# A change to a kernel

A Trainium2 kernel in Tile. Each change is traced through the code before it is run; then its result is given, and at the end why.

## The inputs

From the reference program:

~~~python
D_MODEL = 1024
BATCH = 1
SEQ = 512
DEPTH = 2
DEC_BATCH = 8
DEC_SEQ = 8
PAST_LEN = 4096
PAGE_SIZE = 128
N_MIXERS = 4
ALPHA = (2 * DEPTH) ** 0.25
BETA = (8 * DEPTH) ** -0.25
LN_EPS = 1e-5
RMS_EPS = 1e-5
S5_WIDTH = D_MODEL
S5_GROUP = 16
S5_GROUPS = S5_WIDTH // S5_GROUP
S5_STATE = 64
POOL_WIDTH = D_MODEL
POOL_WINDOWS = (2, 4, 8, 16)
POOL_GROUP = POOL_WIDTH // len(POOL_WINDOWS)
POOL_BUF = max(POOL_WINDOWS) - 1
CMLP_WIDTH = D_MODEL
CMLP_CHUNK = 128
CMLP_HEADS = 4
CMLP_HEAD_DIM = CMLP_WIDTH // CMLP_HEADS
SSD_INNER = 2 * D_MODEL
SSD_HEAD_DIM = 64
SSD_HEADS = SSD_INNER // SSD_HEAD_DIM
SSD_STATE = 128
SSD_GROUPS = 4
SSD_CONV = 4
SSD_CHUNK = 128
SSD_CONV_DIM = SSD_INNER + 2 * SSD_GROUPS * SSD_STATE
SSD_PROJ = SSD_INNER + SSD_CONV_DIM + SSD_HEADS
PEER_HEADS = 8
PEER_NKEYS = 128
PEER_EXPERTS = PEER_NKEYS * PEER_NKEYS
PEER_TOPK = 16
PEER_QDIM = 256
PEER_HALF = PEER_QDIM // 2
PEER_BLOCK = 128
kernel_name = 'hybrid_s5_pool_gmlp_ssd_peer_step'
~~~

The reference program's inputs, by name, type and shape:

~~~text
x_prompt: float32 [1, 512, 1024]
x_sample: float32 [8, 8, 1024]
state_s5_re: float32 [8, 64, 64]
state_s5_im: float32 [8, 64, 64]
state_pool: float32 [8, 15, 1024]
state_ssd_conv: float32 [8, 3, 3072]
state_ssd: float32 [8, 32, 64, 128]
s5_w_in: float32 [1024, 1024]
s5_a_re: float32 [64, 64]
s5_a_im: float32 [64, 64]
s5_log_dt: float32 [64]
s5_b_re: float32 [64, 64, 16]
s5_b_im: float32 [64, 64, 16]
s5_c_re: float32 [64, 16, 64]
s5_c_im: float32 [64, 16, 64]
s5_d: float32 [1024]
s5_w_glu: float32 [1024, 1024]
s5_b_glu: float32 [1024]
s5_w_out: float32 [1024, 1024]
pool_w_in: float32 [1024, 1024]
pool_w_grp: float32 [4, 256, 256]
pool_scale: float32 [1024]
pool_w_out: float32 [1024, 1024]
cmlp_w_in: float32 [1024, 2048]
cmlp_b_in: float32 [2048]
cmlp_ln_g: float32 [1024]
cmlp_ln_b: float32 [1024]
cmlp_w_s: float32 [4, 128, 128]
cmlp_b_s: float32 [4, 128]
cmlp_w_out: float32 [1024, 1024]
ssd_w_in: float32 [1024, 5152]
ssd_conv_w: float32 [4, 3072]
ssd_conv_b: float32 [3072]
ssd_dt_bias: float32 [32]
ssd_a_log: float32 [32]
ssd_d: float32 [32]
ssd_norm_g: float32 [2048]
ssd_w_out: float32 [2048, 1024]
ln1_g: float32 [2, 1024]
ln1_b: float32 [2, 1024]
ln2_g: float32 [2, 1024]
ln2_b: float32 [2, 1024]
peer_w_q: float32 [2, 1024, 2048]
peer_keys: float32 [2, 8, 2, 128, 128]
peer_u: float32 [2, 16384, 1024]
peer_v: float32 [2, 16384, 1024]
~~~

## The kernel

This version passes the check below. Parts that the changes do not touch are left out, as marked.

~~~python
from contextlib import ExitStack
import numpy as np
import concourse.bass as bass
import concourse.tile as tile
from concourse import mybir
F32 = mybir.dt.float32
F32R = mybir.dt.float32r
F16 = mybir.dt.float16
I32 = mybir.dt.int32
U32 = mybir.dt.uint32
AF = mybir.ActivationFunctionType
OP = mybir.AluOpType
# ... lines 13 to 15 left out
D = 1024
KD = 8
SEQ = 512
NB = 8
TS = 64
NT = SEQ + TS
NC = 72
ND = 384
NX = 640
ALPHA = float(4.0 ** 0.25)
EPS = 1e-5
MAGIC = 12582912.0
GS = 16384.0
STEP = -1.0
# ... lines 30 to 36 stand in the diff
OFF = [0, 16, 24, 29, 33, 36, 38, 40] + list(range(42, 50))
class Weights:
    def __init__(self, k, pool, srcs):
        self.k, self.pool, self.srcs = k, pool, srcs
        self.raw, self.hl = {}, {}
        self.nl = self.nh = self.ns = self.nu = 0
    def load(self, n):
        while self.nl < min(n, len(self.srcs)):
# ... lines 45 to 49 left out
    def high(self, n):
        while self.nh < min(n, len(self.srcs)):
            self.load(self.nh + 1)
            nk = self.srcs[self.nh][1]
            h = self.pool.tile([128, KD, 128], F32R, name="wh", bufs=2)
            self.k.nc.scalar.activation(h[:, :nk], self.raw[self.nh], AF.Copy)
            self.hl[self.nh] = [h]
            self.nh += 1
    def split(self, n):
        self.high(n)
        while self.ns < min(n, len(self.srcs)):
            nk = self.srcs[self.ns][1]
            h, l = self.hl[self.ns][0], self.pool.tile([128, KD, 128], F32R, name="wl", bufs=2)
            e = self.k.nc.gpsimd if self.srcs[self.ns][2:] else self.k.nc.vector
            e.tensor_tensor(l[:, :nk], self.raw.pop(self.ns), h[:, :nk].bitcast(F32), op=OP.subtract)
            self.hl[self.ns].append(l)
            self.ns += 1
    def next(self, ahead=1):
        self.split(self.nu + 1)
        self.load(self.nu + 3)
        w = self.hl.pop(self.nu)
        self.nu += 1
        return w
    def next_raw(self):
        if self.nh > self.nu:
            return None
        self.load(self.nu + 3)
        w = self.raw.pop(self.nu)
        self.nu += 1
        self.nh = self.ns = self.nu
# ... lines 80 to 85 left out
class K:
    def __init__(self, tc, I, O, dbg=None):
        self.tc, self.nc, self.I, self.O, self.dbg = tc, tc.nc, I, O, dbg or {}
        self.st, self.pre = {}, []
    def mm(self, out, lhsT, rhs, start, stop):
        self.nc.tensor.matmul(out, lhsT, rhs, start=start, stop=stop)
    def split(self, h, l, src):
        self.nc.scalar.activation(h, src, AF.Copy)
        self.nc.vector.tensor_tensor(l, src, h.bitcast(F32), op=OP.subtract)
    def pool(self, st, name, **kw):
        kw = dict(bufs=1, side="right", reuse_waits="tile") | kw
        return st.enter_context(self.tc.tile_pool(name=name, **kw))
    def ps(self):
        return self.psa.tile([128, 512], F32, name="pa")
    def psB(self):
        return self.psb.tile([128, 512], F32, name="pb")
    def run(self):
        with ExitStack() as ctx:
# ... lines 104 to 113 left out
            for layer in range(2):
                if layer:
                    srcs += [(I["pw_in"][m], KD) for m in range(KD)] + [(I["w_grp"][m], 2) for m in range(KD)]
                srcs += [(I["w_q"][layer, c], KD, "pool") for c in range(16)] + [(I["U"][layer, a], KD) for a in ORDER]
# ... lines 118 to 120 left out
            for layer in range(2):
                self.s5() if layer == 0 else self.pool_mixer()
                self.peer(layer)
    def consts(self):
        nc, c = self.nc, self.const
        V, G = nc.vector, nc.gpsimd
        it = c.tile([128, 128], I32, name="it")
        G.iota(it, pattern=[[1, 128]], base=0, channel_multiplier=-1)
        self.ident = c.tile([128, 128], F32, name="ident")
        V.tensor_scalar(self.ident, it, 0.0, None, op0=OP.is_equal)
        self.fold = c.tile([128, 128], F32, name="fold")
        V.tensor_scalar(it, it, 63, None, op0=OP.bitwise_and)
        V.tensor_scalar(self.fold, it, 0.0, None, op0=OP.is_equal)
# ... lines 134 to 136 left out
    def route_consts(self, c):
        nc = self.nc
        V, G = nc.vector, nc.gpsimd
        it2 = c.tile([128, 16], I32, name="it2")
        G.iota(it2, pattern=[[1, 16]], base=0, channel_multiplier=0)
        self.off = c.tile([128, 2, 16], F16, name="off")
        for r in range(16):
            G.memset(self.off[:, 0, r:r + 1], float(OFF[r]))
            G.memset(self.off[:, 1, r:r + 1], float(OFF[r] - (OFF[r - 1] if r else 0)))
        self.iota16 = c.tile([128, 16], F16, name="iota16")
        V.tensor_copy(self.iota16, it2)
    def passthrough(self):
# ... lines 149 to 161 left out
        for b in range(NB):
            Q.dma_start(O["ssd_s"][b].rearrange("h p n -> (h p) n"), I["state_ssd"][b].rearrange("h p n -> (h p) n"))
            yield
    def proj(self, outs, w, xh, xl, nk=KD, k0=0, ks=None):
        h, l = w
        for k in ks or range(nk):
            for i, (a, b) in enumerate(((h, xh), (h, xl), (l, xh))):
                for o, sl in outs:
                    self.mm(o, a[:, k, :], b[:, k0 + k, sl], k == 0 and i == 0, k == nk - 1 and i == 2)
    def exp_(self, out, x, p, tag):
        V = self.nc.vector
        n = x.shape[1]
        m, r, q = (p.tile([128, n], F32, name=f"{tag}{i}") for i in range(3))
        ti = p.tile([128, n], I32, name=f"{tag}i")
        yield V.tensor_scalar(r, x, 88.0, -87.0, op0=OP.min, op1=OP.max)
        yield V.tensor_scalar(m, r, 1.4426950408889634, MAGIC, op0=OP.mult, op1=OP.add)
        yield V.tensor_scalar(m, m, MAGIC, None, op0=OP.subtract)
        yield V.scalar_tensor_tensor(r, m, -0.693359375, r, op0=OP.mult, op1=OP.add)
        V.tensor_scalar(ti, m, 127.0, None, op0=OP.add)
        yield V.scalar_tensor_tensor(r, m, 2.12194440e-4, r, op0=OP.mult, op1=OP.add)
        V.tensor_scalar(ti, ti, 23, None, op0=OP.logical_shift_left)
        yield V.tensor_scalar(q, r, 1.0 / 40320, None, op0=OP.mult)
        for f in (5040.0, 720.0, 120.0, 24.0, 6.0, 2.0, 1.0):
            yield V.scalar_tensor_tensor(q, q, 1.0 / f, r, op0=OP.add, op1=OP.mult)
        yield V.scalar_tensor_tensor(out, q, 1.0, ti.bitcast(F32), op0=OP.add, op1=OP.mult)
    def sincos(self, sn, cs, ang, p):
        V = self.nc.vector
        n = ang.shape[1]
        m, r, z, s, c = (p.tile([128, n], F32, name=f"sc{i}") for i in range(5))
        yield V.tensor_scalar(m, ang, 0.15915494309189535, MAGIC, op0=OP.mult, op1=OP.add)
        yield V.tensor_scalar(m, m, MAGIC, None, op0=OP.subtract)
# ... lines 193 to 195 left out
        yield V.tensor_scalar(r, r, 0.5, None, op0=OP.mult)
        yield V.tensor_tensor(z, r, r, op=OP.mult)
# ... lines 198 to 205 left out
        V.scalar_tensor_tensor(s, s, 1.0, r, op0=OP.add, op1=OP.mult)
        yield V.scalar_tensor_tensor(c, c, -0.5, z, op0=OP.add, op1=OP.mult)
        V.scalar_tensor_tensor(cs, s, -2.0, s, op0=OP.mult, op1=OP.mult)
        yield V.tensor_scalar(c, c, 1.0, None, op0=OP.add)
        V.tensor_scalar(cs, cs, 1.0, None, op0=OP.add)
        yield V.scalar_tensor_tensor(sn, s, 2.0, c, op0=OP.mult, op1=OP.mult)
    def s5(self):
        tc, nc, I, O = self.tc, self.nc, self.I, self.O
        V, G, A, S = nc.vector, nc.gpsimd, nc.scalar, nc.sync
# ... lines 215 to 217 left out
        p2 = self.pool(R2, "s5c")
# ... lines 219 to 245 left out
        def powered(E, jobs, a, b, last):
            def args(e, w):
                n, k = e.stop - e.start, len(range(9)[w])
                sh = [128, n, k, 16]
# ... lines 250 to 258 left out
        def params():
            dt, mag, ang, sn, cs, lad = (small(k) for k in ("dt", "mag", "ang", "sn", "cs", "lad"))
            den, t1, t2 = (small(k) for k in ("den", "t1", "t2"))
# ... lines 262 to 285 left out
            for b in (1, 2, 4):
                sh = [128, b, 64]
# ... lines 288 to 300 left out
            fr, fi, lm = sn, cs, mag
# ... lines 302 to 373 left out
        for _ in par:
            pass
        R2.close()
        p2 = self.pool(R2, "s5d")
# ... lines 378 to 420 left out
        for h in range(2):
            rows, e = slice(64 * h, 64 * h + 64), slice(32 * h, 32 * h + 32)
# ... lines 423 to 425 left out
        for b in (1, 2, 4):
            sh = [128, b, 32]
# ... lines 428 to 439 left out
        def steps(jobs):
            ws = []
# ... lines 442 to 480 left out
        for q in range(4):
# ... lines 482 to 486 left out
            for g4 in range(0, 16, 4):
                o = self.ps()
                for a in range(4):
                    for h in range(2):
                        rows = slice(64 * h, 64 * h + 64)
# ... lines 492 to 495 left out
        for g0 in range(0, 64, 8):
# ... lines 497 to 507 left out
            if g0 % 16 == 8:
                gs = slice(g0 - 8, g0 + 8)
# ... lines 510 to 515 left out
        for st in (R4, R3, R2, R1, R0):
            st.close()
        per = self.per = self.ctx.enter_context(tc.tile_pool(name="per", bufs=1, side="right", reuse_waits="tile"))
# ... lines 519 to 523 left out
        p5 = L1.enter_context(tc.tile_pool(name="s5f", bufs=1, reuse_waits="tile"))
        gH = p5.tile([128, KD, NT], F32R, name="gH"); gL = p5.tile([128, KD, NT], F32R, name="gL")
# ... lines 526 to 535 left out
        def states():
            hf = HF.rearrange("p a r g -> p (a r) g")
            for a0, n in ((0, 2), (2, 4), (6, 4), (10, 4), (14, 4)):
# ... lines 539 to 543 left out
                for a in range(n):
                    nm = "s5_re" if a % 2 == 0 else "s5_im"
# ... lines 546 to 548 left out
        def gate(m, o):
# ... lines 550 to 584 left out
        gate(*last)
        L1.close()
        L0.close()
        self.out_proj(0)
        R0.close()
    def out_load(self, wsrc, layer, p):
# ... lines 591 to 595 left out
        ln = self.ln_load("ln1", layer, *(p.tile([128, D], F32, name=n) for n in ("gain", "bias")))
        self.wo = part, parts, ln, {}, p
    def out_split(self, n, p):
        part, parts, ln, hl, _ = self.wo
        while len(hl) < min(n, 16):
# ... lines 601 to 605 left out
            if len(parts) < 16:
                parts.append(part(len(parts)))
    def out_proj(self, layer):
        nc, I = self.nc, self.I
        oH, oL = self.xH, self.xL
        st = ExitStack()
        p = self.pool(st, f"wo{layer}")
        part, parts, ln, hl, _ = self.wo
        def res(tt):
            for half in range(2):
                o = self.ps()
                for k in range(KD):
                    self.out_split(8 * half + k + 3, p)
                    h, l = hl[8 * half + k]
                    a, b = oH[:, k, 128 * tt:128 * tt + 128], oL[:, k, 128 * tt:128 * tt + 128]
                    self.mm(o, a, h, k == 0, False)
                    self.mm(o, a, l, False, False)
                    self.mm(o, b, h, False, k == KD - 1)
                xs = self.x[:, tt, 512 * half:512 * half + 512]
                yield nc.vector.scalar_tensor_tensor(xs, xs, ALPHA, o, op0=OP.mult, op1=OP.add)
                yield self.stats(tt, half, p)
        self.norms(res, ln, p, lambda tt: None, True, False)
        if f"x1_{layer}" in self.dbg:
            nc.sync.dma_start(self.dbg[f"x1_{layer}"], self.x)
        st.close()
    def ln_load(self, name, layer, gain, bias):
        nc, I = self.nc, self.I
        nc.sync.dma_start(gain, I[name + "_g"][layer:layer + 1, :].to_broadcast([128, D]))
        nc.sync.dma_start(bias, I[name + "_b"][layer:layer + 1, :].to_broadcast([128, D]))
        return gain, bias
    def stats(self, tt, half, p):
        if half == 0:
            self.st[tt] = p.tile([128, 2, 6], F32, name=f"st{tt}")
        self.nc.vector.bn_stats(self.st[tt][:, half, :], self.x[:, tt, 512 * half:512 * half + 512])
    def layer_norm(self, tt, ln, p):
        V = self.nc.vector
        x = self.x[:, tt, :]
        v = p.tile([128, 5], F32, name="rs", bufs=2)
        ve, y, t, mv = v[:, 0:1], v[:, 1:2], v[:, 2:3], v[:, 3:5]
        yield V.bn_aggr(mv, self.st.pop(tt))
        yield V.tensor_scalar(ve, mv[:, 1:2], EPS, -0.5, op0=OP.add, op1=OP.mult)
        yi = y.bitcast(I32)
        yield V.scalar_tensor_tensor(x, x, mv[:, 0:1], ln[0], op0=OP.subtract, op1=OP.mult)
        yield V.tensor_scalar(yi, ve.bitcast(I32), 1, None, op0=OP.arith_shift_right)
        yield V.tensor_scalar(yi, yi, -1, 0x1ef759df, op0=OP.mult, op1=OP.add)
        for _ in range(3):
            yield V.scalar_tensor_tensor(t, y, ve, y, op0=OP.mult, op1=OP.mult)
            yield V.scalar_tensor_tensor(y, t, 1.5, y, op0=OP.add, op1=OP.mult)
        yield V.scalar_tensor_tensor(x, x, y, ln[1], op0=OP.mult, op1=OP.add)
    def early(self):
        w, o = self.W.next(), self.ps()
        self.proj([(o[:, :ND], slice(0, ND))], w, self.xH, self.xL)
        self.pre.append((w, o))
        if len(self.pre) == 1:
            self.W.ahead()
    def projected(self, n):
        if self.pre:
            w, o = self.pre.pop(0)
            outs = [(self.ps()[:, :NT - ND], slice(ND, NT))]
            self.proj(outs, w, self.xH, self.xL)
            outs.insert(0, (o[:, :ND], slice(0, ND)))
        else:
            outs = [(self.ps()[:, :b - a], slice(a, b)) for a, b in ((0, n), (n, NT))]
            self.proj(outs, self.W.next(), self.xH, self.xL)
        return outs
    def norms(self, res, ln, p, then, transposed, beside):
        run = {}
        def rest(tt):
            yield from self.layer_norm(tt, ln, p)
            then(tt)
            if transposed:
                yield from self.transpose_x(tt)
        for _ in res(0):
            pass
        for tt in range(5):
            a, b = rest(tt), res(tt + 1) if tt < 4 else iter(())
            c = run.pop(tt - 1, iter(()))
            for i, _ in enumerate(a):
                if beside:
                    next(b, None)
                if i in (0, 5, 7):
                    next(c, None)
                if i == 11:
                    break
            for _ in b:
                pass
            for _ in c:
                pass
            if transposed and tt > 2:
                self.early()
            run[tt] = a
        for _ in run[4]:
            pass
    def transpose_x(self, tt):
        cols = slice(128 * tt, 128 * tt + 128)
        q = []
        for k0 in (0, 4):
            q.append(self.psB())
            for k in range(4):
                self.nc.tensor.transpose(q[-1][:, 128 * k:128 * k + 128], self.x[:, tt, 128 * (k0 + k):128 * (k0 + k) + 128], self.ident)
            self.nc.scalar.activation(self.xH[:, k0:k0 + 4, cols], q[-1].rearrange("p (k t) -> p k t", k=4), AF.Copy)
        yield
        for k0, o in zip((0, 4), q):
            h = self.xH[:, k0:k0 + 4, cols]
            yield self.nc.vector.tensor_tensor(self.xL[:, k0:k0 + 4, cols], o.rearrange("p (k t) -> p k t", k=4), h.bitcast(F32), op=OP.subtract)
    def pool_mixer(self):
        tc, nc, I, O = self.tc, self.nc, self.I, self.O
        V, G, A, S = nc.vector, nc.gpsimd, nc.scalar, nc.sync
        st, st2 = ExitStack(), ExitStack()
        po_ = self.pool(st, "pmo")
        oH, oL = self.xH, self.xL
        sc = po_.tile([128, KD], F32, name="sc")
        S.dma_start(sc, I["pool_scale"])
        p = self.pool(st2, "pm")
        cp = p.tile([128, KD, 16 + SEQ], F32, name="cp")
        cs = p.tile([128, KD, NB, 24], F32, name="cs")
        sp = p.tile([128, KD, NB, 15], F32, name="sp")
# ... lines 723 to 725 left out
        S.dma_start(O["pool_s"][:, 0:7, :], I["state_pool"][:, 8:15, :])
        G.memset(cp[:, :, :16], 0.0)
        G.memset(cs[:, :, :, 0:1], 0.0)
        G.tensor_copy(cs[:, :, :, 1:16], sp)
        cf = p.tile([128, 16], F32, name="cf")
        rc = p.tile([128, 4, 16], F32, name="rc")
        V.tensor_copy(cf, ci)
        for g in range(4):
# ... lines 734 to 741 stand in the diff
                cur = src
# ... lines 743 to 756 stand in the diff
                w_ = n if buf is cp else TS
                sp_ = pH[:, ms, dst0:dst0 + w_], pL[:, ms, dst0:dst0 + w_], po
                out.append(lambda sp_=sp_: self.split(*sp_))
            return out
        late = []
        for m in range(KD):
            outs = self.projected(ND)
            self.W.ahead()
            (a, _), (b, _) = outs
            A.activation(cp[:, m, 16:16 + ND], a, AF.Copy)
            A.activation(cp[:, m, 16 + ND:], b[:, :SEQ - ND], AF.Copy)
# ... lines 768 to 774 stand in the diff
                for h in range(2):
                    o = self.ps()
                    for a in range(4):
                        m = 4 * h + a
                        t = cp[:, m, SEQ:]
                        if sample:
                            t = p.tile([128, TS], F32, name="rt", bufs=2)
                            G.tensor_copy(t.rearrange("p (b t) -> p b t", b=NB), cs[:, m, :, 16:])
                        nc.tensor.transpose(o[:n, 128 * a:128 * a + 128], t, self.ident)
                    A.activation(row[:n, 512 * h:512 * h + 512], o[:n, :], AF.Copy)
                if not sample:
                    S.dma_start(O["pool_p"][0], row[1:16, :])
                else:
                    for b in range(NB):
                        S.dma_start(O["pool_s"][b, 7:15, :], row[8 * b:8 * b + 8, :])
# ... lines 790 to 796 stand in the diff
            if m == 6:
                rows()
                self.out_split(WS[1], po_)
            w = self.W.next()
            o = [self.ps(), self.ps()]
            self.proj([(o[0], slice(0, SEQ)), (o[1][:, :TS], slice(SEQ, NT))], w, pH, pL, nk=2, k0=2 * (m // 2))
            self.W.ahead()
            s_ = sc[:, m:m + 1]
            A.activation(oH[:, m, :SEQ], o[0], AF.Copy, scale=s_)
            V.scalar_tensor_tensor(oL[:, m, :SEQ], o[0], s_, oH[:, m, :SEQ].bitcast(F32), op0=OP.mult, op1=OP.subtract)
            o2 = o[1][:, None, :TS].to_broadcast([128, 2, TS])
            h2, l2 = (t[:, m, SEQ:].rearrange("p (r t) -> p r t", r=2) for t in (oH, oL))
            A.activation(h2, o2, AF.Copy, scale=s_)
            V.scalar_tensor_tensor(l2, o2, s_, h2.bitcast(F32), op0=OP.mult, op1=OP.subtract)
        st2.close()
        self.out_proj(1)
        st.close()
# ... lines 814 to 825 stand in the diff
        xT = p2.tile([128, KD, ND], F32, name="xT")
        G.tensor_tensor(xT, self.xH[:, :, :ND].bitcast(F32), self.xL[:, :, :ND].bitcast(F32), op=OP.add)
        pr = self.pool(rk, "pr")
        it = pr.tile([128, 128], I32, name="it")
# ... lines 830 to 837 stand in the diff
        def kload(q):
            kraw[q] = pq.tile([128, 4, 128], F32, name="kraw", bufs=2)
            S.dma_start(kraw[q], I["keysT"][layer][:, 4 * q:4 * q + 4])
        def ksplit(q):
            h = pq.tile([128, 4, 128], F32R, name="kH", bufs=2); l = pq.tile([128, 4, 128], F32R, name="kL", bufs=2)
            self.split(h, l, kraw[q])
            khl[q] = (h, l)
        kload(0)
        kload(1)
        def scores(c, qH, qL):
            o = [self.psB(), self.psB()]
            kH, kL = khl[c // 4]
            sc = pq.tile([128, 5, 128], F32, name="sc", bufs=3)
            for tt in range(5):
                ts = slice(128 * tt, 128 * tt + 128)
                d = o[tt // 4][:, 128 * (tt % 4):128 * (tt % 4) + 128]
                for i, (a, b) in enumerate(((qH, kH), (qH, kL), (qL, kH))):
                    self.mm(d, a[:, ts], b[:, c % 4, :], i == 0, i == 2)
            A.activation(sc[:, :4].rearrange("p a b -> p (a b)"), o[0], AF.Copy)
# ... lines 857 to 863 stand in the diff
            self.W.ahead()
            if c % 4 == 0:
                ksplit(c // 4)
                if c // 4 + 2 < 4:
                    kload(c // 4 + 2)
            if layer == 0:
                next(self.pt, None)
            if prev:
                s_ = (c - 1, scores(c - 1, *prev))
            qH = pq.tile([128, NX], F32R, name="qH", bufs=2); qL = pq.tile([128, NX], F32R, name="qL", bufs=2)
            for o, cols in outs:
                n = min(SEQ, cols.stop) - cols.start
                self.split(qH[:, cols.start:cols.start + n], qL[:, cols.start:cols.start + n], o[:, :n])
                if cols.stop > SEQ:
                    self.split(*(t[:, SEQ:].rearrange("p (r t) -> p r t", r=2) for t in (qH, qL)),
# ... lines 879 to 893 stand in the diff
                a0 = a // NA * NA
                S.dma_start(t.rearrange("p k a t -> p k (a t)"), GD[:, :, a0:a0 + NA, :].rearrange("k b a t -> b k (a t)"))
                Gt[a // NA] = t
            return Gt[a // NA][:, :, a % NA, :]
        def vload(n):
            if n < 128 and n not in vraw:
                t = pv[0].tile([128, D], F32, name="vr", bufs=3)
                S.dma_start(t, I[f"peer_v{layer}"][128 * n:128 * n + 128, :])
# ... lines 902 to 915 stand in the diff
        def spill():
            n, o = last
            g = p2.tile([128, ND], F32, name="g", bufs=3)
            A.activation(g, o[:, :ND], AF.Gelu_apprx_tanh)
            A.dma_start(SD[ORDER[n]], g)
        while not done or NP < NPL:
            credit += CR[len(pv)]
            o = self.psB()
            w = self.W.next_raw()
            if w is None:
                self.proj([(o[:, :ND], slice(0, ND))], self.W.next(), self.xH, self.xL)
            else:
                for k in range(KD):
                    self.mm(o[:, :ND], w[:, k, :], xT[:, k, :], k == 0, k == KD - 1)
# ... lines 930 to 933 left out
            if self.gready:
                gcredit += GC[len(pv)]
            while gcredit >= 1:
                next(gs, None)
                gcredit -= 1
                credit -= 1.25
                pulled += 1
            while credit > 0 and not done:
                c = next(bg, None)
                if c is None:
# ... lines 944 to 950 left out
        print('NP', NP, pulled)
        before = pulled
        rt.close()
        pe = self.pool(ct, "pe")
        pe2.append(self.pool(ct, "pe2"))
        gtile(0)
        ab = [self.ps() for _ in range(6)]
        spilled = set(ORDER[:NP])
        seq = [("s" if a in spilled else "f", a) for a in range(128)]
        sraw, vhl = {}, {}
        def gload(n):
            if n < 128 and seq[n][0] == "s" and seq[n][1] not in sraw:
                g = pe2[0].tile([128, ND], F32, name="gs", bufs=2)
                S.dma_start(g, SD[seq[n][1]])
                sraw[seq[n][1]] = g
        def vsplit(n):
            if n < 128 and n not in vhl:
                h = pe.tile([128, D], F32R, name="vh", bufs=2)
                l = pe.tile([128, D], F32R, name="vl", bufs=2)
                self.split(h, l, vraw[n])
                vhl[n] = (h, l)
        def sstep():
            w = self.W.next()
            o = self.psB()
            self.proj([(o[:, :ND], slice(0, ND))], w, self.xH, self.xL)
            self.W.ahead()
            g = pe.tile([128, ND], F32, name="g", bufs=PRE + 1)
            A.activation(g, o[:, :ND], AF.Gelu_apprx_tanh)
            return g
        def weights(n, g):
            a = seq[n][1]
            v = g.rearrange("p (k t) -> p k t", k=12)
            V.tensor_tensor(v[:, :10], v[:, :10], gtile(a), op=OP.mult)
            for k in (10, 11):
                V.tensor_tensor(v[:, k], v[:, k], kept[k][:, a], op=OP.mult)
# ... lines 986 to 999 stand in the diff
                gload(n)
        fr = {}
        fn = [n for n in range(128) if seq[n][0] == "f"]
        nxt = PRE
        for n in fn[:PRE]:
            fr[n] = sstep()
        vsplit(0)
        wt = weights(0, fr.pop(0) if seq[0][0] == "f" else sraw.pop(seq[0][1]))
        for n in range(128):
            vload(n + 3)
            gload(n + 2)
            vsplit(n + 1)
# ... lines 1012 to 1028 stand in the diff
                    o = ab[2 * tt + h]
                elif tt == 3:
                    o = acc[:, 0, 512 * h:512 * h + 512]
                else:
                    o = self.ps()
                    self.mm(o, self.fold, acc[:, 1, 512 * h:512 * h + 512], True, True)
                yield V.scalar_tensor_tensor(xs, xs, ALPHA, o, op0=OP.mult, op1=OP.add)
                yield self.stats(tt, h, pe)
        self.norms(ffn, ln, pe, lambda tt: None if layer == 0 else S.dma_start(self.O["y"][:, tt], self.x[:, tt]), layer == 0, True)
        if f"x2_{layer}" in self.dbg:
# ... lines 1039 to 1044 stand in the diff
        for s, v, i in sets:
            V.max(v[:, 0:8], s)
        for s, v, i in sets:
            V.max_index(i[:, 0:8], v[:, 0:8], s)
        for s, v, i in sets:
            V.match_replace(s, v[:, 0:8], s, -3.0e38)
        for s, v, i in sets:
# ... lines 1052 to 1091 stand in the diff
        stg = None
        ph = self.pool(st, "hots")
        pl = begin()
        def hots(i):
            ts = slice(8 * i, 8 * i + 8)
            bcs = lambda t: t[:, None, ts].to_broadcast(sh)
            Bm = ph.tile(sh, F16, name="Bm", bufs=2); Am = ph.tile(sh, F16, name="Am", bufs=1)
            AH = ph.tile(sh, F16, name="AH", bufs=2); AL = ph.tile(sh, F16, name="AL", bufs=2)
            V.tensor_tensor(Bm, self.iota8, bcs(i2T), op=OP.is_equal)
            V.tensor_tensor(Am, self.iota8, bcs(i1T), op=OP.is_equal)
            V.tensor_tensor(AH, Am, bcs(gH), op=OP.mult)
            V.tensor_tensor(AL, Am, bcs(gL), op=OP.mult)
            return Bm, AH, AL
        prev = None
        for i in range(49):
            new = hots(i) if i < 48 else None
            if i:
# ... lines 1109 to 1111 left out
                for t4 in range(2):
                    o = self.ps()
                    for t in range(4):
                        d = o[:, 128 * t:128 * t + 128]
                        self.mm(d, Bm[:, :, 4 * t4 + t], AH[:, :, 4 * t4 + t], True, False)
                        self.mm(d, Bm[:, :, 4 * t4 + t], AL[:, :, 4 * t4 + t], False, True)
                    t0 = 8 * ((i - 1) % 4) + 4 * t4
                    A.activation(stg[:, :, t0:t0 + 4].rearrange("p a t -> p t a"), o.rearrange("p (t a) -> p t a", t=4), AF.Copy, scale=1.0 / GS)
                if i % 4 == 0:
                    if i // 4 <= 10:
                        S.dma_start(GD[i // 4 - 1], stg)
                    else:
                        kept[i // 4 - 1] = stg
            prev = new
# ... lines 1126 to 1138 stand in the diff
            n = 16 // (a0 + 1)
            sh = [128, n8, na, n]
            o = OFF[a0]
# ... lines 1142 to 1197 stand in the diff
        for u, n in ((0, 128), (1, 64)):
            for j0 in range(0, n, 16):
                for j in range(j0, j0 + 16):
                    t = rows(I[f"peer_u{layer}"], u, j)
                    V.scalar_tensor_tensor(t, t, 1.0, self.x[:, 3 + u], op0=OP.mult, op1=OP.mult, accum_out=act[:, u, j:j + 1])
                    yield
                sl = act[:, u, j0:j0 + 16]
                A.activation(sl, sl, AF.Gelu_apprx_tanh)
                V.tensor_tensor(sl, sl, ggate[:, u, j0:j0 + 16], op=OP.mult)
                for j in range(j0, j0 + 16):
                    t = rows(I[f"peer_v{layer}"], u, j)
                    w = act[:, u, j:j + 1]
                    if j == 0:
                        V.tensor_scalar(acc[:, u], t, w, None, op0=OP.mult)
                    else:
                        V.scalar_tensor_tensor(acc[:, u], t, w, acc[:, u], op0=OP.mult, op1=OP.add)
                    yield
def prep(inputs):
    a = {k: np.asarray(v) for k, v in inputs.items()}
    C = np.ascontiguousarray
    X = np.concatenate([a["x_prompt"][0], a["x_sample"].reshape(TS, D)], 0)
# ... lines 1219 to 1222 left out
    r["x0"] = C(X2.reshape(5, 128, D).transpose(1, 0, 2))
    wu = lambda w: C(w.reshape(w.shape[0] // 128, 128, w.shape[1] // 128, 128).transpose(2, 1, 0, 3))
    wv = lambda w: C(w.reshape(KD, 128, 2, 512).transpose(2, 0, 1, 3))
    r["w_in"] = wu(a["s5_w_in"]); r["w_glu"] = wu(a["s5_w_glu"]); r["w_out"] = wv(a["s5_w_out"])
    pe = lambda v: v.reshape((32, 2) + v.shape[1:]).transpose((2, 1, 0) + tuple(range(3, v.ndim + 1))).reshape((64, 64) + v.shape[2:])
# ... lines 1228 to 1233 left out
    h0 = np.stack([a["state_s5_re"], a["state_s5_im"]], 1).reshape(NB, 2, 32, 128)
    r["h0"] = C(h0.transpose(3, 0, 1, 2).reshape(128, NB * 64))
    col = lambda v: C(v.reshape(KD, 128).T)
    r["s5_b_glu"] = col(a["s5_b_glu"])
    r["s5_d"] = C(np.broadcast_to(a["s5_d"].reshape(32, 2, 1, 16), (32, 2, 4, 16)).reshape(32, 128).T)
# ... lines 1239 to 1241 left out
    r["pool_st"] = C(a["state_pool"].reshape(NB, 15, KD, 128).transpose(3, 2, 0, 1))
# ... lines 1243 to 1251 left out
OUTS = {
    "y": (128, 5, D), "s5_re_p": (1, 64, 64), "s5_im_p": (1, 64, 64), "pool_p": (1, 15, D),
    "conv_p": (1, 3, 3072), "ssd_p": (1, 32, 64, 128), "s5_re_s": (NB, 64, 64), "s5_im_s": (NB, 64, 64),
    "pool_s": (NB, 15, D), "conv_s": (NB, 3, 3072), "ssd_s": (NB, 32, 64, 128),
}
def kernel(**inputs):
    import concourse.bacc as bacc
    from concourse.bass_utils import run_bass_kernel_spmd
    arrays = prep(inputs)
    nc = bacc.Bacc("TRN2", target_bir_lowering=False, num_devices=1)
    I = {n: nc.dram_tensor("in_" + n, v.shape, mybir.dt.from_np(v.dtype), kind="ExternalInput").ap() for n, v in arrays.items()}
    O = {n: nc.dram_tensor("out_" + n, v, F32, kind="ExternalOutput").ap() for n, v in OUTS.items()}
# ... lines 1264 to 1267 left out
    y = g["y"].transpose(1, 0, 2).reshape(NX, D)
    return (y[:SEQ].reshape(1, SEQ, D), y[SEQ:NT].reshape(NB, 8, D), g["s5_re_p"], g["s5_im_p"], g["pool_p"], g["conv_p"],
            g["ssd_p"], g["s5_re_s"], g["s5_im_s"], g["pool_s"], None, g["conv_s"], g["ssd_s"])
~~~

## The check

Each version is built for the chip and then run in the instruction-level simulator with its race detector on. The run must end, and the outputs must be finite and agree with the reference within bounds. A version can fail by a data race, a semaphore race, a deadlock, NaN or inf, wrong values, a read of memory that it has not written, or a refusal by the build. The simulator fills memory that was never written with NaN and refuses most reads of bytes that still belong to an earlier tile. Tile gives a tile its slot at its first write; tiles of one tag take their slots in the order in which the code first writes them, while other ready work may be reordered; a deadlock over slots is found when the kernel is built.

## Change 1, to the kernel above

~~~diff
--- before.py
+++ after.py
@@ -30,7 +30,8 @@
 NG = 12
 CR0, CR, GC, PRE = -10.0, (7.5, 7.5), (2.25, 2.25), 1
 NPL = 44
-XB, WS, WG = 5, (3, 2), 2
+XB, WS, WG, LEFT = 5, (3, 2), 3, 0
+PA = 5
 VL = (43, 44, 45)
 ORDER = [a for a in range(128) if (a + 1) * NPL // 128 > a * NPL // 128]
 ORDER += [a for a in range(128) if a not in ORDER]
@@ -734,8 +735,8 @@
             V.tensor_scalar(rc[:, g, :], cf, float(2 << g), None, op0=OP.min)
         V.reciprocal(rc, rc)
         pH = p.tile([128, KD, NT], F32R, name="pH"); pL = p.tile([128, KD, NT], F32R, name="pL")
-        def windows(g):
-            ms, out = slice(2 * g, 2 * g + 2), []
+        def windows(g, m0, nm):
+            ms, out = slice(m0, m0 + nm), []
             for buf, n, dst0 in ((cp, SEQ, 0), (cs, 8, SEQ)):
                 sh = [128, 2, 16 + SEQ] if buf is cp else [128, 2, NB, 24]
                 src, cut = buf[:, ms], lambda t, a, b: t[:, :, a:b] if buf is cp else t[:, :, :, a:b]
@@ -743,14 +744,14 @@
                 for j in range(g + 1):
                     d = 1 << j
                     lo = 16 - ((2 << g) - (2 << j))
-                    nx = p.tile(sh, F32, name=f"win{dst0}", bufs=2)
+                    nx = p.tile(sh, F32, name=f"win{dst0}", bufs=2)[:, :nm]
                     V.tensor_tensor(cut(nx, lo, 16 + n), cut(cur, lo, 16 + n), cut(cur, lo - d, 16 + n - d), op=OP.add)
                     cur = nx
-                po = p.tile([128, 2, n] if buf is cp else [128, 2, NB, n], F32, name=f"po{dst0}", bufs=2)
+                po = p.tile([128, 2, n] if buf is cp else [128, 2, NB, n], F32, name=f"po{dst0}", bufs=2)[:, :nm]
                 V.scalar_tensor_tensor(po, cut(cur, 16, 16 + n), 1.0 / (2 << g), cut(src, 16, 16 + n), op0=OP.mult, op1=OP.subtract)
                 if buf is cp:
-                    t = p.tile([128, 2, 16], F32, name="po16", bufs=2)
-                    V.tensor_tensor(t, cur[:, :, 16:32], rc[:, g:g + 1, :].to_broadcast([128, 2, 16]), op=OP.mult)
+                    t = p.tile([128, 2, 16], F32, name="po16", bufs=2)[:, :nm]
+                    V.tensor_tensor(t, cur[:, :, 16:32], rc[:, g:g + 1, :].to_broadcast([128, nm, 16]), op=OP.mult)
                     V.tensor_tensor(po[:, :, :16], t, src[:, :, 16:32], op=OP.subtract)
                 else:
                     po = po.rearrange("p m b t -> p m (b t)")
@@ -768,7 +769,7 @@
             A.activation(cs[:, m, :, 16:], b[:, SEQ - ND:].rearrange("p (b t) -> p b t", b=NB), AF.Copy)
             for f in late:
                 f()
-            late = windows(m // 2) if m % 2 and m < 7 else []
+            late = windows(m // 2, m - 1, 2) if m % 2 and m < 7 else windows(3, 6, 1) if m == 6 else []
         def rows():
             for sample, n in ((False, 16), (True, TS)):
                 row = p.tile([TS, D], F32, name="row", bufs=1)
@@ -790,7 +791,7 @@
         self.out_load(I["pw_out"], 1, po_)
         for m in range(KD):
             if m == WG:
-                late = windows(3)
+                late = windows(3, 7, 1)
             if m == 5:
                 for f in late:
                     f()
@@ -814,12 +815,13 @@
     def peer(self, layer):
         tc, nc, I = self.tc, self.nc, self.I
         V, G, A, S = nc.vector, nc.gpsimd, nc.scalar, nc.sync
-        st, rt, rk, rq, ct = (ExitStack() for _ in range(5))
+        st, rt, rk, rq, ct, lg = (ExitStack() for _ in range(6))
         pg = self.pool(st, "pg")
         gidx = pg.tile([128, 2, 128], I32, name="gidx")
         ggate = pg.tile([128, 2, 128], F32, name="ggate")
         acc = pg.tile([128, 2, D], F32, name="acc")
-        gs = self.gather(layer, pg, gidx, ggate, acc)
+        pgr = []
+        gs = self.gather(layer, pg, pgr, gidx, ggate, acc)
         GD = self.dram.tile([10, 128, 128, 32], F32, name=f"GD{layer}")
         SD = self.dram.tile([128, 128, ND], F32, name=f"SD{layer}")
         p2 = self.pool(rt, "pr2")
@@ -830,8 +832,20 @@
         G.iota(it, pattern=[[1, 128]], base=0, channel_multiplier=0)
         self.iota8 = p2.tile([128, 128, 8], F16, name="iota8")
         A.activation(self.iota8, it[:, :, None].to_broadcast([128, 128, 8]), AF.Copy)
-        tv = pr.tile([128, 5, 16, 16], F32, name="tv")
-        ti = pr.tile([128, 5, 16, 16], U32, name="ti")
+        tops_ = [[pr.tile([128, 2, 5, 4, 16] if q < 2 else [128, 5, 8, 16], dt, name=f"{n}{q}") for q in (0, 2)]
+                 for n, dt in (("tv", F32), ("ti", U32))]
+        tv, ti = (lambda tt, c, t=t: t[0][:, c // 4, tt, c % 4] if c < 8 else t[1][:, tt, c - 8] for t in tops_)
+        LG = ExitStack()
+        kept, pv, pe2, Gt, vraw = {}, [], [], {}, {}
+        def begin():
+            pv.append(self.pool(LG, "pv", side="left"))
+            return pv[0]
+        def ending(i):
+            if i in VL:
+                vload(VL.index(i))
+        self.gready, self.half = False, 0
+        ps2 = self.pool(rk, "st2")
+        bg = self.routing(tops_, p2, pr, ps2, rk, gidx, ggate, GD, kept, begin, ending)
         pq = self.pool(rq, "pq")
         kraw, khl = {}, {}
         self.zp = pq
@@ -857,7 +871,7 @@
             A.activation(sc[:, 4], o[1][:, :128], AF.Copy)
             return sc
         def tops(c, sc):
-            self.top16([(sc[:, tt], tv[:, tt, c], ti[:, tt, c]) for tt in range(5)])
+            self.top16([(sc[:, tt], tv(tt, c), ti(tt, c)) for tt in range(5)])
         prev = prev2 = None
         for c in range(16):
             outs = self.projected(NT // 2)
@@ -879,15 +893,18 @@
                                o[:, None, n:].to_broadcast([128, 2, TS]))
             if prev2:
                 tops(*prev2)
+                if c > 5:
+                    for _ in range(PA):
+                        if self.half == 0:
+                            next(bg)
             prev2 = s_ if prev else None
             prev = (qH, qL)
         s_ = (15, scores(15, *prev))
         tops(*prev2)
         tops(*s_)
         rq.close()
-        LG = ExitStack()
-        NA, pv, pe2 = 4, [], []
-        kept, Gt, vraw = {}, {}, {}
+        pgr.append(self.pool(lg, "grow", side="left"))
+        NA = 4
         def gtile(a):
             if a // NA not in Gt:
                 t = pe2[0].tile([128, 10, NA, 32], F32, name="Gt", bufs=2)
@@ -902,14 +919,6 @@
                 vraw[n] = t
                 if n > 2:
                     gtile(n)
-        def begin():
-            pv.append(self.pool(LG, "pv", side="left"))
-            return pv[0]
-        def ending(i):
-            if i in VL:
-                vload(VL.index(i))
-        bg = self.routing(tv, ti, p2, rk, gidx, ggate, GD, kept, begin, ending)
-        self.gready = False
         pulled, nsteps = 0, 384
         credit, gcredit, done = CR0, 0.0, False
         NP, last = 0, None
@@ -986,14 +995,14 @@
             wh = pe2[0].tile([128, ND], F32R, name="wwh", bufs=2); wl = pe2[0].tile([128, ND], F32R, name="wwl", bufs=2)
             self.split(wh, wl, g)
             return wh, wl
-        def vprod(n, w):
-            wh, wl = w
-            h, l = vhl.pop(n)
+        def vprod(ns, ws):
             for tt in range(3):
                 ts = slice(128 * tt, 128 * tt + 128)
-                for i, (a, b) in enumerate(((wh, h), (wh, l), (wl, h))):
-                    for q in range(2):
-                        self.mm(ab[2 * tt + q], a[:, ts], b[:, 512 * q:512 * q + 512], n == 0 and i == 0, n == 127 and i == 2)
+                for n, (wh, wl) in zip(ns, ws):
+                    h, l = vhl[n]
+                    for i, (a, b) in enumerate(((wh, h), (wh, l), (wl, h))):
+                        for q in range(2):
+                            self.mm(ab[2 * tt + q], a[:, ts], b[:, 512 * q:512 * q + 512], n == 0 and i == 0, n == 127 and i == 2)
         for n in range(3):
             vload(n)
             if n < 2:
@@ -1012,17 +1021,20 @@
             if nxt < len(fn) and fn[nxt - PRE + 1] <= n + 2:
                 fr[fn[nxt]] = sstep()
                 nxt += 1
-            vprod(n, wt)
+            if n < 126:
+                vprod((n,), (wt,))
             if n + 1 < 128:
                 kind, a = seq[n + 1]
-                wt = weights(n + 1, fr.pop(n + 1) if kind == "f" else sraw.pop(a))
-            while pulled < before + (nsteps - before) * (n + 1) / 128:
+                old, wt = wt, weights(n + 1, fr.pop(n + 1) if kind == "f" else sraw.pop(a))
+            if n == 126:
+                vprod((126, 127), (old, wt))
+            while pulled < min(nsteps - LEFT, before + (nsteps - before) * (n + 1) / 128):
                 next(gs, None)
                 pulled += 1
-        for _ in gs:
-            pass
         ln = self.ln_load("ln2", layer, *(pv[0].tile([128, D], F32, name="vr", bufs=3) for _ in range(2)))
         def ffn(tt):
+            if tt == 4:
+                yield from gs
             for h in range(2):
                 xs = self.x[:, tt, 512 * h:512 * h + 512]
                 if tt < 3:
@@ -1039,6 +1051,7 @@
             S.dma_start(self.dbg[f"x2_{layer}"], self.x)
         ct.close()
         LG.close()
+        lg.close()
         st.close()
     def top16(self, sets):
         V = self.nc.vector
@@ -1052,40 +1065,46 @@
             V.max(v[:, 8:16], s)
         for s, v, i in sets:
             V.max_index(i[:, 8:16], v[:, 8:16], s)
-    def routing(self, tv, ti, p, rk, gidx, ggate, GD, kept, begin, ending):
+    def routing(self, tops, p, pr, p2, rk, gidx, ggate, GD, kept, begin, ending):
         nc = self.nc
         V, A, S = nc.vector, nc.scalar, nc.sync
-        i1T = p.tile([128, ND], F16, name="i1T"); i2T = p.tile([128, ND], F16, name="i2T")
-        gH = p.tile([128, ND], F16, name="gH"); gL = p.tile([128, ND], F16, name="gL")
         st = ExitStack()
-        p2 = self.pool(st, "st2")
-        r = {}
+        out = [pr.tile([128, 5, 128], F32, name=n) for n in ("i1", "i2", "gate")]
+        tv, ti = tops
+        for g in range(2):
+            yield from self.stage2(tv[0][:, g], ti[0][:, g], p2, [t[:, :, 32 * g:32 * g + 32] for t in out])
+        self.half = 1
+        yield 0.0
+        unit = lambda ts: self.stage2(tv[1][:, ts], ti[1][:, ts], p2, [t[:, ts, 64:] for t in out])
+        i1, i2, gate = out
+        yield from unit(slice(3, 5))
         for u in range(2):
-            yield from self.stage2(tv[:, 3 + u:4 + u], ti[:, 3 + u:4 + u], 1, p2, r)
             f = p2.tile([128, 128], F32, name="idf")
-            V.scalar_tensor_tensor(f, r["i1"][:, 0], 128.0, r["i2"][:, 0], op0=OP.mult, op1=OP.add)
+            V.scalar_tensor_tensor(f, i1[:, 3 + u], 128.0, i2[:, 3 + u], op0=OP.mult, op1=OP.add)
             if u == 0:
                 V.tensor_copy(gidx[:, 0], f)
-                V.tensor_copy(ggate[:, 0], r["gate"][:, 0])
+                V.tensor_copy(ggate[:, 0], gate[:, 3])
             else:
                 for q in range(2):
                     rows = slice(64 * q, 64 * q + 64)
                     V.tensor_copy(gidx[rows, 1, :64], f[rows, rows])
-                    V.tensor_copy(ggate[rows, 1, :64], r["gate"][rows, 0, rows])
-            self.gready = True
-            yield 0.8
-        for tt in range(3):
-            yield from self.stage2(tv[:, tt:tt + 1], ti[:, tt:tt + 1], 1, p2, r)
+                    V.tensor_copy(ggate[rows, 1, :64], gate[rows, 4, rows])
+        self.gready = True
+        yield 1.6
+        i1T = p.tile([128, ND], F16, name="i1T"); i2T = p.tile([128, ND], F16, name="i2T")
+        gH = p.tile([128, ND], F16, name="gH"); gL = p.tile([128, ND], F16, name="gL")
+        for t0, t1 in ((0, 2), (2, 3)):
+            yield from unit(slice(t0, t1))
             yield STEP
-            o = self.ps()
-            for a, t in enumerate((r["i1"], r["i2"], r["gate"])):
-                nc.tensor.transpose(o[:, 128 * a:128 * a + 128], t[:, 0], self.ident)
-            ts = slice(128 * tt, 128 * tt + 128)
-            A.activation(i1T[:, ts], o[:, 0:128], AF.Copy)
-            A.activation(i2T[:, ts], o[:, 128:256], AF.Copy)
-            A.activation(gH[:, ts], o[:, 256:384], AF.Copy, scale=GS)
-            V.scalar_tensor_tensor(gL[:, ts], o[:, 256:384], GS, gH[:, ts], op0=OP.mult, op1=OP.subtract)
-        st.close()
+            for tt in range(t0, t1):
+                o = self.ps()
+                for a, t in enumerate(out):
+                    nc.tensor.transpose(o[:, 128 * a:128 * a + 128], t[:, tt], self.ident)
+                ts = slice(128 * tt, 128 * tt + 128)
+                A.activation(i1T[:, ts], o[:, 0:128], AF.Copy)
+                A.activation(i2T[:, ts], o[:, 128:256], AF.Copy)
+                A.activation(gH[:, ts], o[:, 256:384], AF.Copy, scale=GS)
+                V.scalar_tensor_tensor(gL[:, ts], o[:, 256:384], GS, gH[:, ts], op0=OP.mult, op1=OP.subtract)
         rk.close()
         yield STEP
         sh = [128, 128, 8]
@@ -1126,13 +1145,14 @@
             ending(i)
             yield 2.4
         st.close()
-    def stage2(self, tv, ti, nt, p, out):
+    def stage2(self, tv, ti, p, out):
         nc = self.nc
         V, A = nc.vector, nc.scalar
-        n8 = 8 * nt
-        T = lambda n, w, dt=F32: p.tile([128, 8, w], dt, name=n)[:, :n8]
+        nt, nh = tv.shape[1], tv.shape[2] // 2
+        n8 = nt * nh
+        T = lambda n, w, dt=F32: p.tile([128, 10, w], dt, name=n)[:, :n8]
         v = tv.rearrange("p t (h s) k -> p (t h) s k", s=2)
-        ids = p.tile([128, 8, 2, 16], F16, name="ids")[:, :n8]
+        ids = p.tile([128, 10, 2, 16], F16, name="ids")[:, :n8]
         V.tensor_copy(ids, ti.rearrange("p t (h s) k -> p (t h) s k", s=2))
         cand = T("cand", 50)
         for a0, na in ((0, 1), (1, 1), (2, 1), (3, 1), (4, 1), (5, 3), (8, 8)):
@@ -1142,56 +1162,59 @@
             V.tensor_tensor(cand[:, :, o:o + na * n].rearrange("p h (a b) -> p h a b", b=n),
                             v[:, :, 0, a0:a0 + na, None].to_broadcast(sh), v[:, :, 1, None, 0:n].to_broadcast(sh), op=OP.add)
         bs, bj = T("bs", 16), T("bj", 16, U32)
-        yield 1.2 * nt
+        x = n8 / 8
+        yield 1.2 * x
         for h in range(0, n8, 4):
-            self.top16([(cand[:, g], bs[:, g], bj[:, g]) for g in range(h, h + 4)])
-            yield 2.5
+            n = min(4, n8 - h)
+            self.top16([(cand[:, g], bs[:, g], bj[:, g]) for g in range(h, h + n)])
+            yield 0.62 * n
         gt, sm = T("gt", 16), T("sm", 1)
-        V.tensor_tensor(gt, bs, bs[:, :, 0:1].to_broadcast([128, n8, 16]), op=OP.subtract)
-        A.activation(gt, gt, AF.Exp)
         jf = T("jf", 16, F16)
         V.tensor_copy(jf, bj)
+        V.tensor_tensor(gt, bs, bs[:, :, 0:1].to_broadcast([128, n8, 16]), op=OP.subtract)
+        dI = T("dI", 16, F16)
+        V.tensor_copy(dI[:, :, 0], ids[:, :, 0, 0])
+        V.tensor_tensor(dI[:, :, 1:], ids[:, :, 0, 1:], ids[:, :, 0, :15], op=OP.subtract)
+        yield 0.7 * x
         sh = [128, n8, 16, 16]
-        rep, hot, prod = (p.tile([128, 8, 16, 16], F16, name=k)[:, :n8] for k in ("rep", "hot", "prod"))
+        rep, hot, prod = (p.tile([128, 10, 16, 16], F16, name=k)[:, :n8] for k in ("rep", "hot", "prod"))
+        A.activation(rep, jf[:, :, :, None].to_broadcast(sh), AF.Copy)
+        A.activation(gt, gt, AF.Exp)
+        heads = lambda t: t.rearrange("p (t h) k -> p t h k", t=nt)
+        flat = lambda t: t.rearrange("p (t h) k -> p t (h k)", t=nt)
         def total(t, o):
             n = 16
             while n > 2:
                 n //= 2
                 V.tensor_tensor(t[:, :, :, :n], t[:, :, :, :n], t[:, :, :, n:2 * n], op=OP.add)
-                yield 0.6 * nt * n / 8
-            V.tensor_tensor(o, t[:, :, :, 0], t[:, :, :, 1], op=OP.add)
-        A.activation(rep, jf[:, :, :, None].to_broadcast(sh), AF.Copy)
-        dI = T("dI", 16, F16)
-        V.tensor_copy(dI[:, :, 0], ids[:, :, 0, 0])
-        V.tensor_tensor(dI[:, :, 1:], ids[:, :, 0, 1:], ids[:, :, 0, :15], op=OP.subtract)
+                yield 0.6 * x * n / 8
+            V.tensor_tensor(o, *(flat(t[:, :, :, i]) for i in (0, 1)), op=OP.add)
+        cb = lambda t: t[:, None, None, :].to_broadcast(sh)
+        V.tensor_tensor(hot, rep, cb(self.off[:, 0]), op=OP.is_ge)
+        b = T("b", 16, F16)
+        V.tensor_tensor(prod, hot, cb(self.off[:, 1]), op=OP.mult)
+        yield 2.3 * x
+        yield from total(prod, flat(b))
+        V.tensor_tensor(b, jf, b, op=OP.subtract)
         V.tensor_reduce(sm, gt, axis=X, op=OP.add)
         V.reciprocal(sm, sm)
-        yield 1.2 * nt
-        cb = lambda t: t[:, None, None, :].to_broadcast(sh)
-        V.tensor_tensor(hot, rep, cb(self.off[:, 0]), op=OP.is_ge)
-        i1, i2, b = T("i1", 16), T("i2", 16), T("b", 16, F16)
-        V.tensor_tensor(prod, hot, cb(self.off[:, 1]), op=OP.mult)
-        yield 2.3 * nt
-        yield from total(prod, b)
-        V.tensor_tensor(b, jf, b, op=OP.subtract)
+        V.tensor_tensor(out[2].rearrange("p t (h k) -> p t h k", k=16), heads(gt), heads(sm).to_broadcast([128, nt, nh, 16]), op=OP.mult)
+        yield 0.6 * x
         A.activation(rep, b[:, :, :, None].to_broadcast(sh), AF.Copy)
-        V.tensor_tensor(gt, gt, sm.to_broadcast([128, n8, 16]), op=OP.mult)
         V.tensor_tensor(prod, hot, dI[:, :, None, :].to_broadcast(sh), op=OP.mult)
-        yield 1.5 * nt
-        yield from total(prod, i1)
+        yield 1.2 * x
+        yield from total(prod, out[0])
         V.tensor_tensor(hot, rep, cb(self.iota16), op=OP.is_equal)
         V.tensor_tensor(prod, hot, ids[:, :, 1, None, :].to_broadcast(sh), op=OP.mult)
-        yield 2.3 * nt
-        yield from total(prod, i2)
-        f = lambda t: t.rearrange("p (t h) k -> p t (h k)", t=nt)
-        out.update(i1=f(i1), i2=f(i2), gate=f(gt))
+        yield 2.3 * x
+        yield from total(prod, out[1])
         yield 0.3
-    def gather(self, layer, p, gidx, ggate, acc):
+    def gather(self, layer, p, pr, gidx, ggate, acc):
         nc, I = self.nc, self.I
         V, A = nc.vector, nc.scalar
         act = p.tile([128, 2, 128], F32, name="gact")
         def rows(table, u, j):
-            t = p.tile([128, D], F32, name="grow", bufs=6)
+            t = pr[0].tile([128, D], F32, name="grow", bufs=6)
             nc.gpsimd.indirect_dma_start(out=t, out_offset=None, in_=table,
                                          in_offset=bass.IndirectOffsetOnAxis(ap=gidx[:, u, j:j + 1], axis=0))
             return t
~~~

### Trace

1. Diff inventory.
 - Constants: `WG` goes 2 to 3; `LEFT = 0` and `PA = 5` are new.
 - `windows(g, m0, nm)`: slices of tags `win0/win512`, `po0/po512`, `po16`; rows `m0..m0+nm` of `cp`, `cs`, `pH`, `pL`.
 - The callers split group 3 into (6,1) and (7,1).
 - `peer`: stack `lg`, and pool `grow` moved to the left side. `tv/ti` become two tiles each. Pool `st2` and generator `bg` are created before `pq`.
 - The projection loop pulls `bg`.
 - `vprod` takes lists, and 126 and 127 are joined.
 - The gather drain moves into `ffn(4)`.
 - `routing`: tiles `i1/i2/gate` of [128,5,128]; units by head group, then by token tile.
 - `stage2`: 10-row scratch, reordered operations, outputs written into slices.

2. Do the windows read written rows? At the end of trip m=6, `windows(3, 6, 1)` runs after the activations into `cp[:, 6]` and `cs[:, 6]`. Its splits run at m=7 through `for f in late`, after which `late` becomes []. In the second loop, m=3 emits `windows(3, 7, 1)` and m=5 runs its splits. The first reader of `pH[:, 6:8]` is m=6, with `k0=2*(m // 2)` = 6 and nk=2. Both rows are present. For g=3, j=0: lo=2, d=1, so it reads from column 1, covered by the memset and the copy of `sp`. All operands have shape [128,1,...]. `po0` has two slots, and the group 2 splits run in trip m=6 just before `windows(3, 6, 1)`, so before the next `po0` is written. Nothing is left hanging.

3. Index layout of the new tops. c in 0..7 goes to `t[0][:, c // 4, tt, c % 4]`, c in 8..15 to `t[1][:, tt, c - 8]`. With c = 2h+s, group 0 holds heads 0,1, group 1 holds heads 2,3, and the second tile holds heads 4..7. `stage2` on `tv[0][:, g]` sees [128,5,4,16]: nt=5, nh=2, n8=10. The merge `(t h)` has t stride 64 and h stride 32, so it is legal. The second tile has t stride 128 and h stride 32 with nh=4, also legal. Output columns are 0:32, 32:64 and 64:128, 16 per head. All 128 columns are filled in the old order. The `t=t` default binds each lambda to its own pair.

4. Can `bg` start group 0 or 1 before its scores are ranked? At trip c, `tops(*prev2)` handles c-2, and the pulls follow it when c > 5. At c=6 ranks 0..4 exist, so group 0 (0..3) is complete. Yields of `stage2` with n8=10: 1; then h=0,4,8 gives 3 (total 4); 0.7x (5); 2.3x (6); `total` 3 (9); 0.6x (10); 1.2x (11); 3 (14); 2.3x (15); 3 (18); 0.3 (19). Pulls: c=6 makes 1-5, c=7 6-10, c=8 11-15, c=9 16-20. Pull 20 enters group 1, after `tops(7)` of the same trip. That is exactly in time. Group 1 yields on pulls 20..38, and pull 39 at c=13 sets `self.half = 1`; the guard stops pull 40. `unit(slice(3, 5))` runs only from the later loop, after `tops(*s_)` for c=15. Each unit reads ranked data.

5. `stage2` operands. The top16 chunks are 4,4,2 for n8=10; 4,4 for 8; 4 for 4. `flat(t[:, :, :, i])` on `prod` has h stride 256 and k stride 16, so (h k) merges evenly as 16*16=256, matching [128,nt,16nh] of the output slice. `heads(sm).to_broadcast([128, nt, nh, 16])` expands a size-1 last dim. Everything is in SBUF.
   Order: `rep` from `jf`, `hot` from `rep`, `prod`, `b`, then `rep` is overwritten from the new `b`, a write-after-read on one tile that is tracked. `hot` survives until the product with `dI`. The exponent is issued before `tensor_reduce(sm, gt...)`. `self.off` and `self.iota16` are made by `route_consts`, whose call site is left out; the functions reading them are not new.

6. Routing after the units. `f` uses `i1[:, 3 + u]` with columns 0:64 from the groups and 64: from unit (3,5). The u=1 part reads `gate[rows, 4, rows]`, the same diagonal blocks as before. `gready` is set after `gidx` and `ggate` are written. Transposes cover tt 0,1 then 2 from `out`, all before `rk.close()`. `st2` and `pr` sit in `rk` in LIFO order, and `pq` above them is closed by `rq.close()` beforehand. `idf` and the other single-slot tags are each used up before the next is first written, so no slot cycle appears.

7. Pool `grow`. `pgr.append` comes before the loop that can see `gready`, and `rows` reads `pr[0]` only at a pull. `pv` is opened on the left later, by `begin()`. The end closes `LG` and then `lg`, the right order. `vload` is a late-bound name in `ending`, set before `bg` gets that far.

8. Space during projection is the new peak candidate. `st2`: 3*5120 + 2000 + 1920 + 40 + 960 + 640 + 512 = 21432 B; `out` is 7680 B. Together 29112 B, against 24576 B for `grow`, which is absent in this phase. Growth is about 4.5 KB. Visible neighbours: x/xH/xL 61440, `pg` 11264, `pr2` 22016, rest of `pr` 10752, `pq` 30208, and weights about 36864 if the raw tag has five slots (that line is left out). The sum is near 201.7 KB decimal plus small constants, against about 212,800 B usable. It appears to fit by about 9 KB, but cannot be formed fully. In the hot phase `grow` has only changed sides.

9. `vprod`. n<126: one product per trip. At n=126: `vsplit(127)` is done, `old, wt` holds 126 and 127, and then both products are issued. `vh`, `vl`, `wwh`, `wwl` have two slots each; 127 takes the slot of 125, whose matmuls were issued on the previous trip. Could the unpopped `vhl` pin a slot? Releases depend on accessors, and `vraw` and `Gt` keep entries too. Start fires only at n=0, i=0. Stop fires at 127, i=2, last in each tt. Each of the six `ab` banks has one group. At n=127 no branch issues a duplicate.

10. The gather tail. `gather` yields 2*128 + 2*64 = 384 times, and the bound at n=127 is min(384, before + (384-before)) = 384. The 384th yield follows the last accumulate, so `acc` is complete before `ffn(3)` reads `acc[:, 0]`. `yield from gs` in `ffn(4)` merely finishes the generator.

11. Does the changed cost stream break NP? The loop still requires NP >= 44, and `spilled` follows whatever NP is reached. The yield of 0.0 is consumed at pull 39, inside projection, so the left-out handling of `c` never meets it.

12. Weighing. No fault was found. The riskiest new access is group 1's read of `ti[0][:, 1]` at pull 20, closed by `tops(*prev2)` with c-2=7 on the same trip, before the pulls. What remains is the unseen part of the SBUF total and the builder's pool placement. The forecast is that the version passes.

Verdict before the run: it passes the check (chance of passing: 83 in 100).

### Result

The version passed the check.

## Why change 1 passed

A near version read memory that it had not written, or went out of bounds:

~~~text
RuntimeError: Attempt to read data for sbuf tensor ti2_3208 (id: 329) accessed memory that's potentially conflicting with
  - wol13_2744 (line 604, 
~~~

From that version to this one:

~~~diff
--- before.py
+++ after.py
@@ -1075,4 +1075,5 @@
             yield from self.stage2(tv[0][:, g], ti[0][:, g], p2, [t[:, :, 32 * g:32 * g + 32] for t in out])
         self.half = 1
+        yield 0.0
         unit = lambda ts: self.stage2(tv[1][:, ts], ti[1][:, ts], p2, [t[:, ts, 64:] for t in out])
         i1, i2, gate = out
~~~

The tightest place is the hand-over in `routing` from the two head groups to `unit(slice(3, 5))`. Each `stage2` over a group has 19 yields and pulls start at c=6, five a trip. So group 0 takes pulls 1 to 19, group 1 takes 20 to 38, and pull 39 is the fourth at c=13. By then `tops(*prev2)` has ranked only c up to 11. The second tile pair is indexed by `c - 8`, so its rows for c=12 to 15 are still unwritten.

Pull 39 runs `self.half = 1` and stops at `yield 0.0`. The guard `if self.half == 0` then skips pull 40. The next `next(bg)` comes after `tops(*s_)`, when all sixteen are ranked.

Without that yield, pull 39 itself runs on into the unit. Its first engine instruction is `V.tensor_copy(ids, ti.rearrange(...))` over all eight rows of `ti2`. The near version's message names `ti2`, whose bytes conflict with the older tile `wol13`. The flag alone cannot stop a generator already inside a pull.

The rule comes from the code: a Python generator runs to its next yield. The check's own text supplies the refusal of bytes that still belong to an earlier tile.

On a chip. No chip run of this version is shown, and a pass in the simulator leaves that open.

The trace in hindsight. The forecast was right. Step 4 decided it: 19 yields a group, group 1 entered at pull 20 after `tops(7)`, and pull 39 at c=13; all recount correctly. It says the guard stops pull 40 but does not say what ends pull 39; step 11 supplies that, with the 0.0 yield consumed inside projection. Step 12 ranks pull 20 as the riskiest access, while the near version broke at pull 39. Step 8's sum lacked the raw weight slot count, and step 5 left the call of `route_consts` unseen. The result settles the doubts about space and building for this version.

To carry over. When a generator is pulled early under a flag that it sets itself, check that a yield stands between setting the flag and the first read of data not yet written, and count which pull reaches it.
